# A change to a kernel

A Trainium2 kernel in raw Bass. Each change is traced through the code before it is run; then its result is given, and at the end why.

## The inputs

From the reference program:

~~~python
D_MODEL = 1024
BATCH = 1
SEQ = 512
DEPTH = 2
DEC_BATCH = 8
DEC_SEQ = 1
PAST_LEN = 1024
PAGE_SIZE = 128
N_HEADS = 8
N_KV = 2
HEAD_DIM = 64
GROUP = N_HEADS // N_KV
WINDOW = 128
BLOCK = WINDOW
GLA_HEADS = 4
GLA_DK = 64
GLA_DV = 128
GATE_RANK = 16
GATE_TAU = 16.0
CHUNK = 16
D_FF = 2816
N_EXPERTS = 8
TOP_K = 2
D_FF_EXPERT = 1408
N_DENSE = (DEPTH + 1) // 2
N_MOE = DEPTH // 2
EPS = 1e-6
Q_W = N_HEADS * HEAD_DIM
KV_W = N_KV * HEAD_DIM
GK_W = GLA_HEADS * GLA_DK
GV_W = GLA_HEADS * GLA_DV
PROJ_W = Q_W + 2 * KV_W + 2 * GK_W + 2 * GV_W + GATE_RANK + 2 * D_MODEL
kernel_name = 'hybrid_swa_gla_adaln_decode_step'
_drawn_inputs = setup_inputs
def setup_inputs(seed: int = 0) -> dict:
    key = jax.random.key(seed)
    ks = jax.random.split(key, 32)
    f32 = jnp.float32
    def nrm(k, shape, scale):
        return jax.random.normal(k, shape, f32) * scale
    cw = min(WINDOW, PAST_LEN)
    D = D_MODEL
    return {
        'x_prompt': nrm(ks[0], (BATCH, SEQ, D), 1.0),
        'x_sample': nrm(ks[1], (DEC_BATCH, DEC_SEQ, D), 1.0),
        'cache_k': nrm(ks[2], (DEPTH, DEC_BATCH, cw, N_KV, HEAD_DIM), 1.0),
        'cache_v': nrm(ks[3], (DEPTH, DEC_BATCH, cw, N_KV, HEAD_DIM), 1.0),
        'state_gla': nrm(ks[4], (DEPTH, DEC_BATCH, GLA_HEADS, GLA_DK, GLA_DV), 4.0),
        'c_prompt': nrm(ks[5], (BATCH, D), 1.0),
        'c_sample': nrm(ks[6], (DEC_BATCH, D), 1.0),
        'ada_w': nrm(ks[7], (DEPTH, D, 6 * D), 0.5 * D ** -0.5),
        'ada_b': nrm(ks[8], (DEPTH, 6 * D), 0.02),
        'norm1_g': 1.0 + nrm(ks[9], (DEPTH, D), 0.05),
        'norm2_g': 1.0 + nrm(ks[10], (DEPTH, D), 0.05),
        'w_in': nrm(ks[11], (DEPTH, D, PROJ_W), D ** -0.5),
        'q_norm_g': 1.0 + nrm(ks[12], (DEPTH, HEAD_DIM), 0.05),
        'k_norm_g': 1.0 + nrm(ks[13], (DEPTH, HEAD_DIM), 0.05),
        'attn_sinks': nrm(ks[14], (DEPTH, N_HEADS), 1.0),
        'gla_wa2': nrm(ks[15], (DEPTH, GATE_RANK, GK_W), GATE_RANK ** -0.5),
        'gla_ba': nrm(ks[16], (DEPTH, GK_W), 0.1),
        'gla_norm_g': 1.0 + nrm(ks[17], (DEPTH, GLA_DV), 0.05),
        'w_branch_a': nrm(ks[18], (DEPTH, Q_W, D), Q_W ** -0.5),
        'w_branch_b': nrm(ks[19], (DEPTH, GV_W, D), GV_W ** -0.5),
        'w_out': nrm(ks[20], (DEPTH, D, D), D ** -0.5),
        'ffn_w_gate': nrm(ks[21], (N_DENSE, D, D_FF), D ** -0.5),
        'ffn_w_up': nrm(ks[22], (N_DENSE, D, D_FF), D ** -0.5),
        'ffn_w_down': nrm(ks[23], (N_DENSE, D_FF, D), D_FF ** -0.5),
        'router_w': nrm(ks[24], (N_MOE, D, N_EXPERTS), D ** -0.5),
        'router_b': nrm(ks[25], (N_MOE, N_EXPERTS), 0.01),
        'moe_w_gate': nrm(ks[26], (N_MOE, N_EXPERTS, D, D_FF_EXPERT), D ** -0.5),
        'moe_w_up': nrm(ks[27], (N_MOE, N_EXPERTS, D, D_FF_EXPERT), D ** -0.5),
        'moe_w_down': nrm(ks[28], (N_MOE, N_EXPERTS, D_FF_EXPERT, D), D_FF_EXPERT ** -0.5),
    }
def setup_inputs(seed=0):
    import zlib
    import numpy as np
    out = dict(_drawn_inputs(seed))
    spreads = {}
    factors = {'q_norm_g': 8.0, 'attn_sinks': 20.65, 'gla_norm_g': 4.816, 'router_b': 5.544}
    for name, (base, spread) in spreads.items():
        noise = np.random.default_rng([zlib.crc32(name.encode()), seed]).standard_normal(out[name].shape)
        drawn = base * np.exp(spread * noise) if base else spread * noise
        out[name] = __import__('jax').numpy.asarray(drawn.astype(out[name].dtype))
    for name, factor in factors.items():
        out[name] = (out[name] * factor).astype(out[name].dtype)
    return out
~~~

## The kernel

This version passes the check below. Parts that the changes do not touch are left out, as marked.

~~~python
from contextlib import ExitStack
import numpy as np
import concourse.bass as bass
from concourse import mybir
F32 = mybir.dt.float32
F32R = mybir.dt.float32r
I32 = mybir.dt.int32
ACT = mybir.ActivationFunctionType
ALU = mybir.AluOpType
AX = mybir.AxisListType.X
P = 128
D = 1024
# ... lines 13 to 15 left out
N = T + NS
# ... lines 17 to 19 left out
NH, NKV, HD = 8, 2, 64
# ... lines 21 to 25 left out
FE = 11
# ... lines 27 to 30 left out
PAIRS = 3
# ... lines 32 to 50 left out
OPEN = 9
# ... lines 52 to 92 left out
def build(nc, xT, cT, wst, cst, sml, wa2, kcT, vc, st, yT, kp, vp, sp_, ks, vs, ss):
    ctx = ExitStack()
    with ctx:
# ... lines 96 to 108 left out
        def sem(name):
            name = STEPS[name][0] if name in STEPS else name
            if name not in sems:
                sems[name] = ctx.enter_context(nc.semaphore(name))
            return sems[name]
# ... lines 114 to 140 left out
        eps = fixed("eps", [P, 1])
# ... lines 142 to 207 left out
        nothing = at("nothing", [P, D], F32, G0 + 29696)
# ... lines 209 to 223 left out
        qrt = at("qrt", [P, 5, N], F32, G0 + 10400)
# ... lines 225 to 255 left out
        S = at("S", [P, NB, 2, 2, GV], F32, G0)
# ... lines 257 to 275 left out
        ps = ctx.enter_context(nc.psum_tensor("ps", [P, 8, 512], F32))
        def pair(p):
            return ps[:, 2 * p:2 * p + 2, 0:HN]
        def two(ap):
            return ap.rearrange("p (a b) -> p a b", a=2)
        base = {}
        jobs = {}
# ... lines 283 to 285 left out
        for l in range(L):
            ne = 2 if l == 0 else E
            for name, ns_, nj in (("n1", 0, 0 if l else 1), ("w1", W1, W1), ("qk", 0, 5), ("w3", W3, W3),
# ... lines 289 to 291 left out
                jobs[name, l] = j
# ... lines 293 to 304 left out
        def place_job(name, l, k, pairs=PAIRS):
            turn[0] = (turn[0] + 1) % pairs
            placed[jobs[name, l] + k] = (turn[0], used[turn[0]])
# ... lines 308 to 310 left out
        for l in range(L):
            for k in range(njobs["n1", l]):
                place_job("n1", l, k)
            for k in range(OPEN):
                place_job("w1", l, k)
                if 3 <= k < 8:
                    place_job("qk", l, k - 3)
            for k in range(OPEN, W1):
                place_job("w1", l, k, 2)
# ... lines 320 to 327 left out
        def psj(j0, k):
            return placed[j0 + k]
        def products_read(eng, name, l):
            for p in range(PAIRS):
                if ends[name, l][p]:
                    eng.wait_ge(acc_free[p], ends[name, l][p])
# ... lines 334 to 340 left out
        acc_free = [sem(f"acc_free{i}") for i in range(PAIRS)]
# ... lines 342 to 389 left out
        PER_LAYER = dict(sq_made=2 * KT, tn_made=2 * KT, hf_made=2 * KT, hfs_made=2, Hh_made=2 * KT, H_made=2 * KT,
# ... lines 391 to 395 left out
                         xs_made=3 * KT, hidh_made=2 * FE, hid_made=2 * FE,
# ... lines 397 to 401 left out
        def upto(name, l, n):
            if name in STEPS:
                shared, place = STEPS[name]
                return l * len(ORDERS[shared]) + place + n
            return n + l * PER_LAYER.get(name, 1)
# ... lines 407 to 477 left out
        def _(pool):
# ... lines 479 to 489 left out
            for l in range(L):
# ... lines 491 to 509 left out
                def keep_gate(m):
                    p, u = psj(jobs["w3", l], m)
                    pool.wait_ge(acc_free[p], u + 1)
# ... lines 513 to 549 left out
            for n in HT_ORDER:
                p, u = psj(jobs["ht", L - 1], HT_JOB[n])
                pool.wait_ge(acc_free[p], u + 1)
# ... lines 553 to 613 left out
        def _(pe):
# ... lines 615 to 630 left out
            def free_pair(j0, k):
                p, u = psj(j0, k)
                if u:
                    pe.wait_ge(acc_free[p], u)
# ... lines 635 to 663 left out
            def to_tokens(n):
                rows = block_rows(n)
                p = free_pair(jobs["ht", L - 1], HT_JOB[n])
# ... lines 667 to 670 left out
            def shift_logits():
                pe.wait_ge(sem("mod_made"), 4)
# ... lines 673 to 678 left out
            def raw_logits(k):
                p, u = psj(jobs["wo", L - 1], k)
                pe.wait_ge(acc_free[p], u + 1)
# ... lines 682 to 938 left out
            for l in range(L):
# ... lines 940 to 945 left out
                if l == 0:
                    pe.wait_ge(sem("const_in"), 16)
                    p = free_pair(jobs["n1", l], 0)
# ... lines 949 to 962 left out
                first_two(base["w1", l], jobs["w1", l], Hh, Hl, "H_made", upto("H_made", l, 0))
                later_chunk(0)
                later_chunk(1)
                def norm_sum(i):
                    p = free_pair(jobs["qk", l], i)
                    pe.wait_ge(sem("qsq_made"), upto("qsq_made", l, i + 1))
                    plain(p, blk, qsq[:, i, :], True, True).then_inc(acc_full[p], 1)
                for k in range(2, OPEN):
                    product8(base["w1", l], jobs["w1", l], k, 0, Hh, Hl)
# ... lines 972 to 1122 left out
                                           kt[q][64 * r:64 * r + 64, n, k0:k0 + rows],
                                           qt[64 * r:64 * r + 64, q, n * P + SUB * i:n * P + SUB * i + SUB],
                                           start=True, stop=True)
                    mm.then_inc(sem(f"at{n}_done"), 1)
                def new_read():
                    pe.wait_ge(sem("att_made"), upto("att_made", l, 3))
                    pe.wait_ge(sem("read_made"), upto("read_made", l, 1))
                    for b in range(NS):
                        for q in range(2):
                            c0 = b * GH + 2 * q
                            mm = pe.matmul(ps[:, 4, c0:c0 + 2], read[:, b, q, :], blk[:, 0:P:HD], start=True, stop=True)
                    mm.then_inc(sem("do_done"), 1)
                def state_read():
                    pe.wait_ge(sem("att_made"), upto("att_made", l, NB))
                    pe.wait_ge(sem("osmp_made"), upto("osmp_made", l, 1))
                    pe.wait_ge(sem("qe_made"), upto("qe_made", l, 1))
                    for n in range(NB):
                        for h in range(GH):
                            q, r = h // 2, h % 2
                            mm = pe.matmul(ps[:, 4 + h, n * P:n * P + P], gvt[:, n, h * GV:h * GV + GV], att[:, n, h, :],
                                           start=True, stop=n == 0)
                            if n:
                                mm = pe.matmul(ps[:, 4 + h, n * P:n * P + P], S[:, n - 1, q, r, :], qe[:, q, n * P:n * P + P],
                                               start=False, stop=True)
                    mm.then_inc(sem("o_done"), 1)
                def head_sums():
                    pe.wait_ge(sem("o_read"), upto("o_read", l, 1))
                    pe.wait_ge(sem("osq_made"), upto("osq_made", l, GH))
                    for half in range(2):
                        for h in range(GH):
                            mm = pe.matmul(ps[STRIP * h:STRIP * h + STRIP, 4 + half, 0:HN], ones[:, 0:STRIP],
                                           mf[:, h, half * HN:half * HN + HN], start=True, stop=True)
                    mm.then_inc(sem("gn_done"), 1)
                def heads_spread(h0):
                    if h0:
                        pe.wait_ge(sem("og_made"), upto("og_made", l, h0))
                    else:
                        pe.wait_ge(sem("gn_ri"), upto("gn_ri", l, 1))
                    for h in range(h0, h0 + 2):
                        for half in range(2):
                            mm = pe.matmul(ps[:, 4 + 2 * (h - h0) + half, 0:HN], ones[STRIP * h:STRIP * h + 1, :],
                                           mf[STRIP * h:STRIP * h + 1, 4, half * HN:half * HN + HN], start=True, stop=True)
                        mm.then_inc(sem(f"gb{h}_done"), 1)
                for k in range(OPEN, W1 + W3):
                    name, i = ("w1", k) if k < W1 else ("w3", k - W1)
                    sl, before = slab_ready(base[name, l], i, 0)
                    p = free_pair(jobs[name, l], i)
                    for b in range(KT):
                        if b == KT // 2 and 13 <= k < 19:
                            weights_turned(k - 11, 1)
                        blocks([(sl, b, Hh[:, b, :], Hl[:, b, :], p, b == 0, b == KT - 1, before if b == 0 else None, acc_full[p])])
                        if k == 23 and b == 4:
                            new_weights_turned()
                        if k == 24 and b == 3:
                            new_attend()
                    if k == OPEN:
# ... lines 1179 to 1184 stand in the diff
                        attend(k - 12)
                    if 9 <= k < 17:
                        scores(k - 9)
                    if 11 <= k < 19:
                        weights_turned(k - 11, 0)
                    if k == 10:
                        decay()
                    if k == 17:
                        decay_sums()
                    if 18 <= k < 20:
                        state_values(k - 18)
                    if k == 20:
                        new_scores()
                    if k == 21:
                        new_rows()
                        keys_turned()
                    if k == 22:
                        state_adds()
                    if 24 <= k < 26:
                        new_state(k - 24)
                    if 26 <= k < 30:
                        block_attend(k - 26)
                    if k == 30:
                        new_read()
                    if k == 31:
                        state_read()
                    if k == 32:
                        head_sums()
                    if k == 34:
                        heads_spread(0)
                s0, j0 = base["br", l], jobs["br", l]
                pe.wait_ge(sem("da_read"), upto("da_read", l, 1))
                for br in range(2):
                    if br:
                        pe.wait_ge(sem("B_made"), upto("B_made", l, 4))
                    for mp in range(4):
                        sl, before = slab_ready(s0, 4 * br + mp, 0)
                        for m in range(2):
                            p = free_pair(j0, 8 * br + 2 * mp + m)
                            blocks([(sl, 4 * m + k, Bh[:, 4 * br + k, :], Bl[:, 4 * br + k, :], p, k == 0, k == 3,
                                     before if m == 0 and k == 0 else None, acc_full[p]) for k in range(4)])
                        if br == 0 and mp == 0:
                            heads_spread(2)
                def square_sum(k):
                    pe.wait_ge(sem("sq_made"), upto("sq_made", l, KT + k + 1))
                    return strip_sums(sq[:, k, :], k == 0, k == KT - 1)
                first_two(base["wo", l], jobs["wo", l], Hh, Hl, "M_made", upto("M_made", l, 0))
                if l:
                    pe.wait_ge(sem("rwg_made"), 2)
                for k in range(2, KT):
                    product8(base["wo", l], jobs["wo", l], k, 0, Hh, Hl)
                    if l:
                        router_sums(k - 2)
                    else:
                        square_sum(k - 2)
                if l == 0:
                    square_sum(KT - 2)
                    square_sum(KT - 1).then_inc(sem("norm_summed"), 1)
                else:
                    router_sums(KT - 2)
                    p = free_pair(jobs["ht", l], 0)
                    for t in range(2):
                        mm = pe.matmul(ps[:, 2 * p, t * P:t * P + P], ones, MSK, start=True, stop=t == 0)
                    pe.matmul(ps[:, 2 * p, P:2 * P], ones, ones, start=False, stop=True).then_inc(acc_full[p], 1)
                    for k in range(KT):
                        raw_logits(k)
                    router_sums(KT - 1).then_inc(sem("norm_summed"), 1)
                    pe.wait_ge(sem("hraw_made"), 1)
                    for k in range(KT):
                        mm = pe.matmul(ps[0:NS, 6, 48:48 + E], hf[:, k, T:N], sm[:, S_RW + k * E:S_RW + k * E + E],
                                       start=k == 0, stop=k == KT - 1)
                    mm.then_inc(sem("raw_done"), 1)
                    pe.wait_ge(sem("hf_made"), KT)
                    to_tokens(0)
                    pe.wait_ge(sem("ri_made"), nth_norm(l, 1))
                    pe.matmul(ps[:, 7, 192:192 + NS], ident[:, 3 * STRIP:3 * STRIP + 1].broadcast_to([P, P]), ri[:, P:SN],
                              start=True, stop=True)
                    pe.matmul(ps[:, 7, 200:200 + NB], ri[:, 0:P], ident[:, 0:P:STRIP], start=True, stop=True)
                    pe.matmul(ps[0:NS, 7, 200 + NB:201 + NB], ri[:, P:SN], ident[:, 3 * STRIP:3 * STRIP + 1], start=True, stop=True
                              ).then_inc(sem("ri_spread"), 1)
                    pe.wait_ge(sem("lgs_made"), 1)
                    pe.matmul(ps[:, 6, 0:NB * E], lgs[:], ident.rearrange("p (n c) -> p n c", n=NB)[:, :, 0:E], start=True, stop=True
                              ).then_inc(sem("rl_turned"), 1)
                    to_tokens(1)
                if l:
                    p = free_pair(jobs["ht", l], HT_JOB[1] + 1)
                    for k in range(KT):
                        mm = pe.matmul(ps[:, 2 * p + k // 4, (k % 4) * P:(k % 4) * P + P],
                                       mod[:, l, 3 * KT + k, 0:1].broadcast_to([P, P]), ident, start=True, stop=True)
                    mm.then_inc(acc_full[p], 1)
                    experts(l)
                    continue
                ne = 2
                s0, j0 = base["ff", l], jobs["ff", l]
                def next_square_sum(k):
                    pe.wait_ge(sem("sq_made"), upto("sq_made", 1, k + 1))
                    mm = strip_sums(sq_next[:, k % 2, :], k == 0, k == KT - 1)
                    mm.then_inc(sem("sq_read") if k + 1 < KT else sem("norm_summed"), 1)
                for k in range(2):
                    next_modulation(k)
                scales_spread(l, 1, scale_bank(l, 1))
                for k in range(2, EARLY):
                    next_modulation(k)
                first_two(s0, j0, Hh, Hl, "H_made", upto("H_made", l, KT))
                next_modulation(EARLY)
                next_modulation(EARLY + 1)
                for e in range(ne):
                    for k in range(0 if e else 2, 2 * FE):
                        sl, before = slab_ready(s0, k, e * FE)
                        p = free_pair(j0, e * 30 + k)
# ... lines 1295 to 1306 stand in the diff
                            blocks([(sl, bi % KT, hidh[:, k, :], hidl[:, k, :], p, k == 0, k == FE - 1,
                                     before if bi % KT == 0 else None, acc_full[p])])
                            if bi % KT == KT - 1:
                                next_modulation(EARLY + e * EXP_SLABS + 2 * FE + bi // KT)
                        if e and m:
                            next_square_sum(m - 1)
                next_square_sum(KT - 1)
        @block.scalar
        def _(act):
            steps = [0]
            def link(inst):
                steps[0] += 1
                inst.then_inc(sem("act_step"), 1)
                act.wait_ge(sem("act_step"), steps[0])
            def split_high(s0, k, i=0):
                sl, u = slot(s0, k + LEAD, i)
                r = r_use(s0, k + LEAD, i)
                act.wait_ge(raw_full[sl], 16 * (u + 1))
                if sl == SLOTS - 1:
                    act.wait_ge(split_used[sl], r + 1)
                elif not (isinstance(r, int) and r == 0):
                    act.wait_ge(split_used[sl], r)
                act.activation(wh[:, sl, :], raw[:, sl, :], ACT.Copy).then_inc(hi_made[sl], 1)
            def take(j0, k):
                p, u = psj(j0, k)
                act.wait_ge(acc_full[p], u + 1)
                return p
            def experts(l):
                p = take(jobs["ht", l], HT_JOB[1] + 1)
                act.activation(shift_rows[:].rearrange("p (a c) -> p a c", a=2), ps[:, 2 * p:2 * p + 2, :], ACT.Copy
                               ).then_inc(acc_free[p], 1)
                act.wait_ge(sem("rt_exp_in"), 1)
                act.activation(r1[5][:], r1[4][:], ACT.Exp).then_inc(sem("rt_exp"), 1)
                p = take(jobs["ht", l], HT_JOB[NB])
                act.activation(hT[NB][0:NS, :].rearrange("p (a c) -> p a c", a=2), ps[0:NS, 2 * p:2 * p + 2, :], ACT.Copy
                               ).then_inc(acc_free[p], 1)
                products_read(act, "wo", l)
                def features_high(seen, half, r, bank=4):
                    act.wait_ge(sem("xt_done"), seen + (r + 1))
                    act.activation(XE[half][:, 0, 4 * (r % 2):4 * (r % 2) + 4, (r // 2) * P:(r // 2) * P + P],
                                   ps[:, bank + r, :].rearrange("p (k c) -> p k c", k=4), ACT.Copy).then_inc(sem("XEh_made"), 1)
                def slab_high(i, k):
                    act.wait_ge(more_full[k % EXP_SLABS % RING], landed(i, k))
                    act.wait_ge(sem("slab_used"), i * PAIR_SLABS + (k + 1))
                    act.activation(split_pair(k % SPLITS)[0], ring(k % EXP_SLABS % RING), ACT.Copy).then_inc(sem("slab_high"), 1)
                for k in range(AHEAD):
                    slab_high(0, k)
                act.wait_ge(sem("order_made"), 1)
                for r in range(4):
                    features_high(0, 0, r)
                def narrow(i, r):
                    def gated(c):
                        rows = chunk_blocks(c) * FEW
                        act.wait_ge(sem("slab_used"), i * PAIR_SLABS + (SPLITS + EXP_SLABS + chunk_end(c) + 1))
                        act.activation(sgm[0:rows, c % 2, 0, 0:P], ps[0:rows, 2 * (c % 2), 0:P], ACT.Silu).then_inc(sem("silu_made"), 1)
                    def hidden_kept(c):
# ... lines 1363 to 1383 left out
                def small(i, r=0):
# ... lines 1385 to 1408 left out
                    if final:
                        for n in range(NB + 1):
                            rows = block_rows(n)
                            act.wait_ge(gathered[n], 32)
                            act.activation(Yg[n][0][0:rows, :], Yg[n][0][0:rows, :], ACT.Copy, scale=w_others[0:rows, 0, n:n + 1]
# ... lines 1414 to 1452 left out
                    large(i, 0)
                    small(i)
                for r in range(1, RANKS - 1):
                    large(full + r, r)
                    narrow(full + r, r)
                large(full + (RANKS - 1), RANKS - 1)
                small(full + (RANKS - 1), RANKS - 1)
            act.wait_ge(sem("c_landed"), 16)
            act.activation(c_pad[:, :, 0:9], c_in[:], ACT.Silu).then_inc(sem("c_made"), 1)
            def first_row(c):
                act.wait_ge(sem("ada_product"), CHUNK * (c + 1))
                if c > 1:
                    act.wait_ge(sem("ada_turned"), c - 1)
                act.activation(ada_row[:, c % 2, :], ps[:, first_bank(c), 0:SCOLS], ACT.Copy).then_inc(sem("row_made"), 1)
            def next_modulation(k):
                if k % CHUNK == 0 and 0 < k <= ADA:
                    act.wait_ge(sem("ada_product"), ada_slabs(k))
                    act.wait_ge(sem("ada_turned"), ada_chunks(k) - 2)
                    act.activation(ada_row[:, (k // CHUNK - 1) % 2, :], ps[:, 6, 0:SCOLS], ACT.Copy).then_inc(sem("row_made"), 1)
            first = base["w1", 0]
            for l in range(L):
                ne = 2 if l == 0 else E
                def norm(name, which):
                    if l == 0 and which == 0:
                        for k in range(KT):
                            act.wait_ge(sem(f"x_in{k // 4}"), 16)
                            act.activation(sq[:, k, :], x[:, k, :], ACT.Square).then_inc(sem("sq_made"), 1)
                        act.wait_ge(sem("eps_made"), 1)
                        p = take(jobs[name, l], 0)
                        act.activation(two(rt[:]), pair(p), ACT.Sqrt, bias=eps[:], scale=1.0 / D).then_inc(acc_free[p], 1)
                        for k in range(LEAD):
                            split_high(first, k - LEAD)
                        first_row(0)
                        first_row(1)
                    elif l == 1 and which == 1:
                        act.wait_ge(sem("norm_summed"), nth_norm(l, which))
                        act.activation(rt[:, 0:SN], ps[:, 7, 0:SN], ACT.Sqrt, bias=eps[:], scale=1.0 / D).then_inc(sem("rt_made"), 1)
                        p = take(jobs["ht", l], 0)
                        act.activation(iota[:], ps[:, 2 * p, 0:2 * P], ACT.Copy).then_inc(acc_free[p], 1)
                        return
                    else:
                        act.wait_ge(sem("norm_summed"), nth_norm(l, which))
                        act.activation(rt[:, 0:QN], ps[:, 7, 0:QN], ACT.Sqrt, bias=eps[:], scale=1.0 / D).then_inc(sem("rt_made"), 1)
                    act.wait_ge(sem("mod_made"), 2 * l + which + 1)
                    act.wait_ge(sem("hfs_made"), upto("hfs_made", l, which + 1))
                    act.activation(Hh[:, :, T:N], hs[:], ACT.Copy).then_inc(sem("Hhs_made"), 1)
                    for k in range(KT):
                        act.wait_ge(sem("tn_made"), upto("tn_made", l, which * KT + k + 1))
                        act.activation(Hh[:, k, 0:T], tn[:, k, 0:T], ACT.Identity, bias=mod[:, l, (3 * which) * KT + k, 0:1]
                                       ).then_inc(sem("Hh_made"), 1)
                norm("n1", 0)
                s0, j0 = base["w1", l], jobs["w1", l]
                def decay_exps():
                    act.wait_ge(sem("dlg_made"), upto("dlg_made", l, 1))
                    link(act.activation(lab[:], las[:], ACT.Abs))
                    link(act.activation(lab[:], lab[:], ACT.Exp, scale=-1.0))
# ... lines 1509 to 1518 stand in the diff
                        weights_copied(k - 11, 1)
                    p = take(jobs["w1", l], k)
                    if Z_Q <= k < Z_Q + 5:
                        act.activation(two(qsq[:, k - Z_Q, :]), pair(p), ACT.Square).then_inc(sem("qsq_made"), 1)
                    act.activation(two(z[:, k, :]), pair(p), ACT.Copy).then_inc(acc_free[p], 1)
                def w3_tile(k):
                    split_high(base["w3", l], k)
                    if STAGES <= k < HELD:
                        act.wait_ge(sem("spilled"), upto("spilled", l, 16 * (k + 1 - STAGES)))
                    if k == 0 and l:
                        act.wait_ge(sem("x_spilled"), 16)
                    if k == HELD:
                        act.wait_ge(sem("cache_out"), upto("cache_out", l, 5 * 16))
                    if W1 + k < 19:
                        weights_copied(W1 + k - 11, 1)
                    p = take(jobs["w3", l], k)
                    if k < HELD:
                        act.activation(two(stage[:, k % STAGES, :]), pair(p), ACT.Copy).then_inc(acc_free[p], 1)
                    else:
                        act.activation(two(g[:, k, :]), pair(p), ACT.Sigmoid).then_inc(acc_free[p], 1)
                def weights_copied(t, c):
                    act.wait_ge(sem("pt_done"), upto("pt_done", l, turns(t, c) + 1))
                    if c:
                        act.wait_ge(sem("av_done"), upto("av_done", l, t - 1))
                    act.activation(PT[t % 2][:, c, :], ps[:, 6, :], ACT.Copy).then_inc(sem("pt_copied"), 1)
                def attended_high(t):
                    n, h = t // 2, 2 * (t % 2)
                    act.wait_ge(sem("av_done"), upto("av_done", l, t + 1))
                    act.activation(Bh[:, h:h + 2, n * P:n * P + P], ps[:, 7, 0:256].rearrange("p (t c) -> p t c", t=2), ACT.Copy).then_inc(sem("avh_made"), 1)
                def exps(t):
                    W = 2 * P if t > 1 else P
                    act.wait_ge(sem("soft_in"), upto("soft_in", l, t + 1))
                    for h in range(4):
                        act.activation(scb[t % 4][:, h, 0:W], scb[t % 4][:, h, 0:W], ACT.Exp, bias=nmx[:, t % 2, h:h + 1],
                                       accum_out=rs[:, t % 2, h:h + 1])
                    act.activation(esk[:, t % 2, 0:4], sk[:, t % 2, 0:4], ACT.Exp).then_inc(sem("exp_done"), 1)
                def group_high(h):
                    act.wait_ge(sem("og_made"), upto("og_made", l, h + 1))
                    act.activation(Bh[:, 4 + h, :], z[:, Z_Q + h, :], ACT.Copy).then_inc(sem("Bh_made"), 1)
                def gates_opened(i):
                    act.wait_ge(sem("gates_back"), upto("gates_back", l, 32))
                    for m in (2 * i, 2 * i + 1):
                        act.activation(g[:, GATE_A + m, :], g[:, GATE_A + m, :], ACT.Sigmoid).then_inc(sem("ga_made"), 1)
                def kt_exps(q):
                    for n in range(NB):
                        for i in range(NI):
                            k0 = SUB * i * (i + 1) // 2
                            ref = n * P + SUB * i + SUB // 2 - 1
                            mm = act.activation(kt[q][:, n, k0:k0 + SUB * (i + 1)], cum[:, q, n * P:n * P + SUB * (i + 1)],
                                                ACT.Exp, scale=-1.0, bias=cum[:, q, ref:ref + 1])
                    mm.then_inc(sem("kt1_exp" if q else "kt0_exp"), 1)
                for k in range(W1 + W3):
                    if k < W1:
# ... lines 1572 to 1580 stand in the diff
                    if 12 <= k < 20:
                        attended_high(k - 12)
                    if 11 <= k < 19:
                        weights_copied(k - 11, 0)
                    if k == 12:
                        act.activation(lab[:], lab[:], ACT.Ln, bias=1.0).then_inc(sem("lab_made"), 1)
                        act.activation(lt[:], lt[:], ACT.Ln, bias=1.0).then_inc(sem("lt_made"), 1)
                    if 9 <= k < 17:
                        exps(k - 9)
                    if k == 17:
                        act.wait_ge(sem("cum_done"), upto("cum_done", l, 1))
                        act.activation(cum[:], ps[:, 4:6, :], ACT.Copy).then_inc(sem("cum_made"), 1)
                        act.wait_ge(sem("cum_made"), upto("cum_made", l, 1))
                        act.wait_ge(sem("qs_made"), upto("qs_made", l, 1))
                        act.activation(qe[:], cum[:], ACT.Exp).then_inc(sem("qe_exp"), 1)
                    if k == 18:
                        act.wait_ge(sem("gvt0_done"), upto("gvt0_done", l, 1))
                        act.activation(gvt[:, 0:2, :], ps[:, 4:6, :], ACT.Copy).then_inc(sem("gvt0_made"), 1)
                        act.wait_ge(sem("qt_in"), upto("qt_in", l, 1))
                        act.activation(qt[:], qt[:], ACT.Exp).then_inc(sem("qt_exp"), 1)
                    if k == 19:
                        act.wait_ge(sem("gvt1_done"), upto("gvt1_done", l, 1))
                        act.activation(gvt[:, 2:4, :], ps[:, 4:6, :], ACT.Copy).then_inc(sem("gvt1_made"), 1)
                        for q in range(2):
                            for n in range(NB):
                                last = n * P + P - 1
                                act.activation(kd[:, q, n * P:n * P + P], cum[:, q, n * P:n * P + P], ACT.Exp, scale=-1.0,
                                               bias=cum[:, q, last:last + 1])
                        act.activation(dec[:], cum[:, :, P - 1::P], ACT.Exp).then_inc(sem("kd_exp"), 1)
                    if k == 20:
                        act.wait_ge(sem("dsoft_in"), upto("dsoft_in", l, 1))
                        link(act.activation(scs[:], scs[:], ACT.Exp))
                        act.activation(ses[:], sts[:], ACT.Exp).then_inc(sem("dexp_done"), 1)
                        kt_exps(1)
                    if k == 21:
                        act.wait_ge(sem("kdt_done"), upto("kdt_done", l, 1))
                        act.wait_ge(sem("cache_out"), upto("cache_out", l, 2 * 16))
                        act.wait_ge(sem("kc_made"), upto("kc_made", l, 1))
                        act.activation(kdt[:].rearrange("p (a b) c -> p a (b c)", a=2), ps[:, 4:6, :], ACT.Copy
                                       ).then_inc(sem("kdt_made"), 1)
                    if k == 22:
                        act.wait_ge(sem("dpt_done"), upto("dpt_done", l, 1))
                        act.activation(pT[:].rearrange("p b h -> p (b h)"), ps[:, 6, 0:NS * NH], ACT.Copy
                                       ).then_inc(sem("pT_made"), 1)
                        act.activation(dcs[:].rearrange("p q b -> p (q b)"), ps[:, 6, 2 * P:2 * P + 2 * NS], ACT.Exp, scale=1.0 / 16
                                       ).then_inc(sem("dcs_made"), 1)
                        kt_exps(0)
                    if k == 23:
                        act.wait_ge(sem("dav_done"), upto("dav_done", l, 1))
                        dav = ps[:, 7, 0:NS * NH].rearrange("p (b k t) -> p k t b", b=NS, k=NKV)
                        for kv in range(NKV):
                            hp = slice(64 * kv, 64 * kv + 64)
                            act.activation(Bh[hp, 0:4, T:N], dav[hp, kv], ACT.Copy).then_inc(sem("dah_made"), 1)
                    if k == 30:
                        act.wait_ge(sem("do_done"), upto("do_done", l, 1))
                        act.activation(osmp[:], ps[:, 4, 0:GH * NS].rearrange("p (b h) -> p h b", b=NS), ACT.Copy, scale=0.125
                                       ).then_inc(sem("osmp_made"), 1)
                    if k == 31:
                        act.wait_ge(sem("o_done"), upto("o_done", l, 1))
                        act.activation(z[:, Z_Q:Z_Q + 4, 0:T], ps[:, 4:8, :], ACT.Copy, scale=0.125)
# ... lines 1641 to 1645 left out
                    if k == 32:
                        act.wait_ge(sem("gn_done"), upto("gn_done", l, 1))
                        act.activation(two(mf[:, 4, :]), pair(2), ACT.Sqrt, bias=eps[:], scale=1.0 / GV).then_inc(sem("gn_root"), 1)
# ... lines 1649 to 1666 left out
                def square(k):
                    p, u = psj(jobs["wo", l], k)
                    act.wait_ge(acc_free[p], u + 1)
                    act.activation(sq[:, k, :], x[:, k, :], ACT.Square).then_inc(sem("sq_made"), 1)
                for k in range(KT):
                    if l == 0 or k + LEAD < KT:
                        split_high(base["wo", l], k)
                    if k == 1:
                        act.activation(spare[:], eps[:], ACT.Sqrt)
# ... lines 1676 to 1679 left out
                s0, j0 = base["ff", l], jobs["ff", l]
# ... lines 1681 to 1683 left out
                def next_square(k):
                    p, u = psj(j0, 30 + 2 * FE + k)
                    act.wait_ge(acc_free[p], u + 1)
# ... lines 1687 to 1689 left out
                for e in range(ne):
                    for m in range(FE):
                        split_high(s0, 2 * m, e * FE)
                        next_modulation(EARLY + e * EXP_SLABS + 2 * m)
                        p = take(j0, e * 30 + 2 * m)
                        act.activation(two(sg[:, m % 2, :]), pair(p), ACT.Silu).then_inc(acc_free[p], 1)
                        split_high(s0, 2 * m + 1, e * FE)
                        next_modulation(EARLY + e * EXP_SLABS + 2 * m + 1)
                        p, u = psj(j0, e * 30 + 2 * m + 1)
                        act.wait_ge(acc_free[p], u + 1)
                        act.activation(hidh[:, m, :], hm[:, m % 3, :], ACT.Copy).then_inc(sem("hidh_made"), 1)
                    for k in range(FE):
                        split_high(s0, 2 * FE + k, e * FE)
                        if e and k == 0:
                            act.activation(spare[:], eps[:], ACT.Sqrt)
# ... lines 1705 to 1710 left out
        def _(dve):
# ... lines 1712 to 1721 left out
            def take(j0, k):
                p, u = psj(j0, k)
                dve.wait_ge(acc_full[p], u + 1)
                return p
# ... lines 1726 to 1728 left out
            dve.memset(eps[:], EPS).then_inc(sem("eps_made"), 1)
# ... lines 1730 to 1741 left out
            def modulation(l, c0):
                dve.wait_ge(sem("ada_turned"), l * (ADA // CHUNK) + ADA // CHUNK)
                link(mod_added(l, c0, ADA // CHUNK))
                for w in range(2):
                    if c0 <= 3 * w + 1:
                        gain_made(l, w).then_inc(sem("mod_made"), 1)
            def add_residual(l, p, m, which, n_tmp):
# ... lines 1749 to 1756 left out
                dve.tensor_tensor(x[:, m, T:N], x[:, m, T:N], xs_tmp[:, m % 2, :], ALU.add).then_inc(acc_free[p], 1)
            def experts(l):
                def flat(t):
                    return t[:].rearrange("p q n -> p (q n)")
                def to_rows(n):
                    p = take(jobs["ht", l], HT_JOB[n])
                    dve.scalar_tensor_tensor(out=hT[n][:].rearrange("p (a c) -> p a c", a=2), in0=ps[:, 2 * p:2 * p + 2, :],
                                             scalar=ri_tok[:, n:n + 1], in1=shift_rows[:].rearrange("p (a c) -> p a c", a=2),
                                             op0=ALU.mult, op1=ALU.add).then_inc(acc_free[p], 1)
                p, u = psj(jobs["ht", l], HT_JOB[1] + 1)
                dve.wait_ge(acc_free[p], u + 1)
# ... lines 1768 to 2010 left out
            for l in range(L):
                ne = 2 if l == 0 else E
                def norm(name, which):
                    gain, shift = (3 * which + 1) * KT, 3 * which * KT
                    if l or which:
                        bank = scale_bank(l, which)
                        ri_all, ri_s = pair(bank // 2), ps[:, bank + 1, HN - NS:HN]
                    else:
                        ri_all, ri_s = two(ri[:]), ri[:, T:N]
                    def scaled(k):
                        dve.scalar_tensor_tensor(out=two(tn[:, k, :]), in0=two(x[:, k, :]), scalar=mod[:, l, gain + k, 0:1], in1=ri_all,
# ... lines 2022 to 2025 left out
                    else:
                        p, u = psj(jobs[name, l], 0)
                        dve.wait_ge(acc_free[p], u + 1)
                        link(dve.reciprocal(ri[:], rt[:]))
                    if l == 0 and which == 0:
                        for k in range(LEAD):
                            split_low(base["w1", 0], k - LEAD)
# ... lines 2033 to 2035 left out
                    else:
                        dve.wait_ge(sem("mod_made"), 2 * l + which + 1)
# ... lines 2038 to 2042 left out
                    if l == 0 and which == 0:
# ... lines 2044 to 2046 left out
                        mod_added(0, 0, 1).then_inc(sem("mod_made"), 1)
                        dve.wait_ge(sem("mod_made"), 1)
# ... lines 2049 to 2061 left out
                def low(k):
                    if k < W1:
                        split_low(base["w1", l], k)
                    else:
                        split_low(base["w3", l], k - W1)
                def normalised(i):
                    p, u = psj(jobs["qk", l], i)
                    dve.wait_ge(acc_free[p], u + 1)
                    link(dve.reciprocal(qrt[:, i, :], qrt[:, i, :]))
                    gain = qg8[:, l:l + 1] if i < 4 else sm[:, S_QK + 2 * l + 1:S_QK + 2 * l + 2]
                    dve.scalar_tensor_tensor(out=z[:, Z_Q + i, :], in0=z[:, Z_Q + i, :], scalar=gain, in1=qrt[:, i, :],
# ... lines 2073 to 2122 left out
                def group_normed(h):
                    dve.wait_ge(sem(f"gb{h}_done"), upto(f"gb{h}_done", l, 1))
                    link(dve.scalar_tensor_tensor(out=two(z[:, Z_Q + h, :]), in0=two(z[:, Z_Q + h, :]),
                                                  scalar=sm[:, S_GN + l:S_GN + l + 1], in1=pair(2 + h % 2),
# ... lines 2127 to 2135 left out
                for k in range(W1 + W3):
# ... lines 2137 to 2142 left out
                    if 4 <= k < OPEN:
                        normalised(k - 4)
                    if k == 8:
                        if l == 0:
                            modulation(0, FIRST // CHUNK)
                        p, u = psj(jobs["w1", l], Z_GA)
                        dve.wait_ge(acc_free[p], u + 1)
# ... lines 2150 to 2258 left out
                s0, j0 = base["br", l], jobs["br", l]
                for mp in range(4):
# ... lines 2261 to 2271 left out
                    for m in range(2):
                        p = take(j0, 2 * mp + m)
                        dve.tensor_tensor(two(g[:, GATE_A + 2 * mp + m, :]), two(g[:, GATE_A + 2 * mp + m, :]), pair(p), ALU.mult
                                          ).then_inc(acc_free[p], 1)
                dve.wait_ge(sem("ga_made"), upto("ga_made", l, HELD - GATE_A))
                products_read(dve, "w3", l)
                for mp in range(4):
                    split_low(s0, 4 + mp)
                    for m in range(2):
                        p = take(j0, 8 + 2 * mp + m)
                        dve.tensor_tensor(two(mf[:, 2 * mp + m, :]), two(g[:, GATE_B + 2 * mp + m, :]), pair(p), ALU.mult
                                          ).then_inc(acc_free[p], 1)
                    p, u = psj(j0, 8 + 2 * mp + 1)
                    dve.wait_ge(acc_free[p], u + 1)
                    p, u = psj(j0, 8 + 2 * mp)
                    dve.wait_ge(acc_free[p], u + 1)
# ... lines 2288 to 2295 left out
                s0, j0 = base["wo", l], jobs["wo", l]
                for k in range(KT):
                    if l == 0 or k + LEAD < KT:
                        split_low(s0, k)
                    p = take(j0, k)
                    add_residual(l, p, k, 0, upto("xs_made", l, k + 1))
                    if l:
                        p, u = psj(j0, k)
                        dve.wait_ge(acc_free[p], u + 1)
# ... lines 2305 to 2348 left out
                s0, j0 = base["ff", l], jobs["ff", l]
                for e in range(ne):
                    for m in range(FE):
                        split_low(s0, 2 * m, e * FE)
                        p, u = psj(j0, e * 30 + 2 * m)
                        dve.wait_ge(acc_free[p], u + 1)
                        split_low(s0, 2 * m + 1, e * FE)
                        p = take(j0, e * 30 + 2 * m + 1)
                        dve.tensor_tensor(two(hm[:, m % 3, :]), two(sg[:, m % 2, :]), pair(p), ALU.mult
                                          ).then_inc(acc_free[p], 1)
                        dve.wait_ge(sem("hidh_made"), upto("hidh_made", l, e * FE + m + 1))
                        dve.tensor_tensor(hidl[:, m, :], hm[:, m % 3, :], hidh[:, m, :].bitcast(F32), ALU.subtract
                                          ).then_inc(sem("hid_made"), 1)
                    if e:
                        modulation(1, 0)
                        dve.wait_ge(sem("mod_made"), 4)
# ... lines 2365 to 2367 left out
                    for k in range(FE):
                        split_low(s0, 2 * FE + k, e * FE)
                        for m in range(KT):
                            if (m * FE + FE - 1) // KT == k:
                                p = take(j0, e * 30 + 2 * FE + m)
                                add_residual(l, p, m, 1, e * KT + upto("xs_made", l, KT + m + 1))
def slabs(inputs):
# ... lines 2375 to 2381 left out
    for l in range(L):
        w = inputs["w_in"][l]
        q = w[:, 0:512].reshape(D, 2, 4, HD).transpose(0, 2, 1, 3).reshape(D, 512)
# ... lines 2385 to 2390 left out
        wa_ = inputs["w_branch_a"][l].reshape(2, 4, HD, D).transpose(1, 0, 2, 3).reshape(512, D)
# ... lines 2392 to 2416 left out
def constants():
# ... lines 2418 to 2421 left out
    c[:, C_BLK:C_BLK + P] = (i[:, None] // HD) == (i[None] // HD)
# ... lines 2423 to 2435 left out
def kernel(**inputs):
# ... lines 2437 to 2471 left out
    def token_rows(a):
        return a.transpose(0, 2, 1).reshape(L, 1, P, NKV, HD)
    return (y[None, 0:T], y[T:N, None],
            token_rows(r["kp"]), token_rows(r["vp"]),
            r["sp"].reshape(L, 2, GK, 2, GV).transpose(0, 3, 1, 2, 4).reshape(L, 1, GH, GK, GV),
            r["ks"].transpose(0, 2, 3, 1).reshape(L, NS, P, NKV, HD),
            r["vs"].transpose(0, 2, 1, 3).reshape(L, NS, P, NKV, HD),
            r["ss"].reshape(L, 2, GK, NS, 2, GV).transpose(0, 3, 4, 1, 2, 5).reshape(L, NS, GH, GK, GV))
~~~

## The check

Each version is built for the chip and then run in the instruction-level simulator with its race detector on. The run must end, and the outputs must be finite and agree with the reference within bounds. A version can fail by a data race, a semaphore race, a deadlock, NaN or inf, wrong values, a read of memory that it has not written, or a refusal by the build. The simulator fills memory that was never written with NaN and refuses most reads of bytes that still belong to an earlier tile. The race detector takes semaphore waits and drains, with what follows from them, as order. Queue order serves between TensorE's matmuls and transposes, except in the row-tile case below; on another engine it does not order a compute instruction's write after an earlier compute instruction's read, whatever the distance. It also counts as data races, when nothing orders them, two engines on one PSUM bank and 32-partition quadrant, reads included; two matmuls from different row tiles of one tiling mode into one bank and quadrant; and two Pool instructions in which different Q7 cores both read or both write the same 16 partitions, the cores being counted from each operand's start partition. A wait on an engine's compute instruction covers its earlier compute instructions. Most reads of SBUF or PSUM bytes last written under another tensor's name are refused, padding included.

## Change 1, to the kernel above

~~~diff
--- before.py
+++ after.py
@@ -1179,6 +1179,8 @@
                         pe.wait_ge(sem("mod_made"), 2 * l + 2)
                         pe.wait_ge(sem("qk_made"), upto("qk_made", l, 5))
                         products_read(pe, "qk", l)
+                        p, u = psj(jobs["w1", l], OPEN - 1)
+                        pe.wait_ge(acc_free[p], u + 1)
                         values_turned()
                         new_decay()
                     if 12 <= k < 20:
@@ -1295,12 +1297,13 @@
                         blocks([(sl, b, Hh[:, b, :], Hl[:, b, :], p, b == 0, b == KT - 1,
                                  before if b == 0 else None, acc_full[p]) for b in range(KT)])
                         next_modulation(EARLY + e * EXP_SLABS + k)
-                    pe.wait_ge(sem("hid_made"), upto("hid_made", l, (e + 1) * FE))
-                    if e:
-                        pe.wait_ge(sem("mod_made"), 4)
                     for m in range(KT):
                         p = free_pair(j0, e * 30 + 2 * FE + m)
+                        if e and m == 1:
+                            pe.wait_ge(sem("mod_made"), 4)
                         for k in range(FE):
+                            if m == 0:
+                                pe.wait_ge(sem("hid_made"), upto("hid_made", l, e * FE + k + 1))
                             bi = m * FE + k
                             if bi % KT == 0:
                                 sl, before = slab_ready(s0, 2 * FE + bi // KT, e * FE)
@@ -1509,10 +1512,15 @@
                     act.wait_ge(sem("plg_made"), upto("plg_made", l, 1))
                     link(act.activation(lt[:], la[:], ACT.Abs))
                     link(act.activation(lt[:], lt[:], ACT.Exp, scale=-1.0))
+                def root_taken(i):
+                    p = take(jobs["qk", l], i)
+                    act.activation(two(qrt[:, i, :]), pair(p), ACT.Sqrt, bias=eps[:], scale=1.0 / HD).then_inc(acc_free[p], 1)
                 def w1_tile(k):
                     if l == 0 and 0 < k <= 8 and k % 2 == 0:
                         first_row(1 + k // 2)
                     split_high(base["w1", l], k)
+                    if 4 <= k < OPEN:
+                        root_taken(k - 4)
                     if k == 11:
                         decay_exps()
                     if 13 <= k:
@@ -1572,9 +1580,6 @@
                         w1_tile(k)
                     else:
                         w3_tile(k - W1)
-                    if 4 <= k < OPEN:
-                        p = take(jobs["qk", l], k - 4)
-                        act.activation(two(qrt[:, k - 4, :]), pair(p), ACT.Sqrt, bias=eps[:], scale=1.0 / HD).then_inc(acc_free[p], 1)
                     if k == OPEN:
                         act.wait_ge(sem("vt_done"), upto("vt_done", l, 1))
                         act.activation(vtok[:].rearrange("p a b -> p (a b)"), ps[:, 6, :], ACT.Copy).then_inc(sem("vtok_made"), 1)
~~~

### Trace

1. The diff, hunk by hunk.
 - PE at `k == OPEN`: a wait on `acc_free[p]` for job `w1` 8, ahead of `values_turned()` and `new_decay()`.
 - PE feed-forward down loop: the single `hid_made` wait becomes one per `k` inside `m == 0`, and `mod_made` 4 moves from before `m == 0` to `m == 1`, after its `free_pair`.
 - ACT: `root_taken(i)` is defined and called inside `w1_tile(k)`, after `split_high` and before `take` of `w1` k.
 - ACT main loop: the old root code after the tile is removed. The buffers are `qrt`, `z`, `hidh`, `hidl` and the PSUM pairs.

2. The ACT order. Old: w1 0..4, root 0, w1 5, root 1, ... w1 8, root 4. New: w1 0..3, root 0, w1 4, root 1, ... w1 7, root 4, w1 8. The placement loop runs `place_job("w1", l, k)`, then `if 3 <= k < 8: place_job("qk", l, k - 3)`. That gives w1 3, qk 0, w1 4, ... w1 7, qk 4, w1 8. The new ACT order equals it.

3. Can root 0 wait for ever? It takes `acc_full` of qk 0. `norm_sum(0)` waits for `qsq_made` 1, which ACT increments in w1 tile `Z_Q`. Root i must therefore follow tile `Z_Q + i`, so `Z_Q` must be at most 3. The value of `Z_Q` and the PE lines calling `norm_sum` are left out. Placement gives evidence:
 - Three pairs rotate: w1 3 on a, qk 0 on b, w1 4 on c, qk 1 on a, w1 5 on b.
 - A PE issuing in that order sends `norm_sum(0)` before product 4, so with `Z_Q` at 4 the passing kernel would already have hung there.
 - If PE does issue product 4 first, that product still needs only pair c, which root 0 does not hold, but `Z_Q` at 4 is then not excluded.
 On the printed evidence a cycle is unlikely; an exact value cannot be shown.

4. The last trip. Root 4 waits for qk 4, placed after w1 7 and before w1 8. For its pair, product 8 needs only earlier frees. Before w1 8 is taken, ACT has freed w1 0..7 and qk 0..4, so PE can go on. `acc_free[p]` rises in placement order on each pair, so every `u + 1` count keeps its meaning.

5. Does `normalised(i)` on DVE still see `z[:, Z_Q + i, :]`? It waits for `acc_free` of qk i, incremented by root i. The z copy of tile `Z_Q + i` precedes root i on ACT given step 3, and a wait on an engine's compute instruction covers its earlier compute instructions. `qrt` slot i is written by that same root instruction. Its reuse is the subject of the next step.

6. `qrt` sits at G0 + 10400 and is now written one tile earlier. With N = 520 it spans 5 * 520 * 4 = 10400 bytes, to G0 + 20800. `S`, at G0, takes 4 * 2 * 2 * 128 * 4 = 8192 bytes and does not reach it. For l = 1, root 0 runs after `take` of qk 0, which covers all earlier PE reads, and after ACT's `tn_made` waits on DVE. The dropped predecessor, product w1 4, would have added only later PE work.

7. What did root 4 following w1 8 guarantee? `products_read(pe, "qk", l)` then implied that tile 8 had been copied out of PSUM into z. From OPEN on, `place_job("w1", l, k, 2)` leaves pair 2, banks 4 and 5, to other work. With root 4 earlier, a tile 8 read on pair 2 could overlap PE writes there, and a z tile might be read too early. The added `pe.wait_ge(acc_free[p], u + 1)` for `OPEN - 1` restores this before `values_turned()`. It can be met: ACT finishes w1 8 before reaching `vt_done` at its own k = 9. Reassigning `p` is harmless, since blocks of this trip are issued and the next trip calls `free_pair`.

8. Other users of `w1` tiles: DVE at k = 8 waits separately for `psj(jobs["w1", l], Z_GA)`. The rest of DVE's, Pool's and the DMA queues' lines near there are left out, so a dependence of tile 8's users through `qk_made` alone cannot be judged.

9. `hid_made` counts. PE now waits for `e * FE + k + 1`: e = 0 gives 1, 6, 11 for k = 0, 5, 10; e = 1 gives 12, 17, 22. DVE increments once per m after writing `hidl[:, m, :]`, having waited for `hidh_made` of the same count. So both operands of `blocks` at k are landed. For m of 1 and above, all eleven were already waited for.

10. Can PE now block too early? `free_pair` of down job 0 and `slab_ready` for slab 22 come before the first `hid_made` wait. The freeing engines need only gate and up products already issued. At bi = 8 PE needs slab 23, split inside ACT's and DVE's loops, which formerly ran with PE stopped before any down slab. Consuming slab 22 earlier removes no split that they need. PSUM reuse is held by `free_pair`, and hidden columns still being written differ from those being read.

11. Why `mod_made` 4 for e = 1? DVE's `modulation(1, 0)` reads turned products after `ada_turned` reaches `l * (ADA // CHUNK) + ADA // CHUNK`. PE's `next_modulation` at m = 0, bi = 7 now precedes the wait. Could it overwrite what DVE reads? Formerly PE stood at `mod_made` 4 until DVE had seen the full count, so every turn was issued before that point; the later call has no chunk left. `next_square_sum(0)`, writing the norm sums, runs after m = 1, beyond the moved wait. Job pairs cannot hold the turned products, being in use throughout gate and up. DVE reaches modulation without any down result, so m = 1 cannot hang.

12. Weighing. No certain fault is met. The riskiest new order is tile 8's pair being reused after root 4; the `OPEN - 1` wait closes it on PE. The down-loop overlap closes by per-k `hid_made`. Left-out consumers of tile 8 and the value of `Z_Q` remain as residual doubt. The forecast is that the check passes.

Verdict before the run: it passes the check (chance of passing: 82 in 100).

### Result

The version passed the check.

## Why change 1 passed

A near version failed with a data race:

~~~text
PsumBankConflict: PSUM bank conflict (core 0): PE WRITE(ps) and the earlier Activation READ(ps) both use PSUM bank 4, partitions 0-31, and nothing orders them: the earlier instruction is Activation instruction #55 and engine PE is only synchronized with Activation instructions through #54.
Prior Instruction I-18105 : ACT Activation wait:S[acc_full2]>=5 out=[dt.float32@z_57_set+4160:[[7800, 128], [1, 520]]] in=[dt.float32@ps_set+2048:[[4096, 128], [512, 2], [1, 260]], 0, 1, 0] func=ActivationFunctionType.Copy  update:S[acc_free2]++1
[cut]
~~~

From that version to this one:

~~~diff
--- before.py
+++ after.py
@@ -1180,4 +1180,6 @@
                         pe.wait_ge(sem("qk_made"), upto("qk_made", l, 5))
                         products_read(pe, "qk", l)
+                        p, u = psj(jobs["w1", l], OPEN - 1)
+                        pe.wait_ge(acc_free[p], u + 1)
                         values_turned()
                         new_decay()
~~~

The weakest place is the PE's first write to banks 4 and 5 after the opening. In layer 0, with `n1` first, the placement loop makes fifteen jobs up to `OPEN`. `qk` 4 is the fourteenth, on pair 1, and `w1` 8 the fifteenth, on pair 2 with u = 4. Later `w1` jobs use only two pairs, so pair 2's banks go to other work.

Before the change ACT ran root 4 after tile 8's copy, so `products_read(pe, "qk", l)` covered that copy. `root_taken(k - 4)` now runs before `take(jobs["w1", l], k)`, and the `qk` waits reach only root 4; on pair 2 they ask for 4. The added `pe.wait_ge(acc_free[p], u + 1)` asks for 5, the count tile 8's copy brings.

The near version lacks only that wait. Its message names a Copy with `S[acc_full2]>=5`, reading `ps_set+2048` (bank 4) into `z_57_set+4160`, which is z tile 8 at 520 per tile. PE is synchronized through Activation #54, likely root 4, and the Copy is #55. The PE writer is not named and its line is not printed; it is unlikely to be in `values_turned()`, since ACT waits for `vt_done` and then copies `vtok` out of `ps[:, 6, :]`, which is bank 6.

The deciding rule, two engines on one bank and quadrant must be ordered, comes from the message; the Trainium skill's PSUM page agrees.

On a chip. No chip run of this version is shown, and a pass in the simulator leaves that open.

The trace in hindsight. Step 10 is false in one detail: `slab_ready` for slab 22 comes after the first `hid_made` wait, because that wait stands before `bi = m * FE + k`; only `free_pair` comes before it. The forecast does not turn on this. Step 7 decided it: root 4 had carried the guarantee that tile 8's copy was done, and the `OPEN - 1` wait restores it; the near version's message confirms both pair 2 and the lost order. The pass settles for the simulator step 3's doubt about `Z_Q`, step 8's about unseen readers of tile 8, and step 11's about the modulation call at bi = 7. Steps 3, 8 and 11 rested on left-out lines; step 7's guess that tile 8 sits on pair 2 is borne out by `acc_full2`, and its early z read is not shown by any run.

To carry over. When an engine's instructions are swapped, list each wait elsewhere that covered the moved-back one only through queue order, here a bank read behind a later instruction's semaphore, and check that the waiter now waits for that instruction's own count or for that of a later compute instruction of its engine, or is otherwise ordered after it.
